# A change to a kernel

A Trainium2 kernel in raw Bass. Each change is traced through the code before it is run; then its result is given, and at the end why.

## The inputs

From the reference program:

~~~python
D_MODEL = 1024
BATCH = 1
SEQ = 512
DEPTH = 1
PLE_DIM = 256
D_CONV = 512
CONV_A_WIDTH = 3
N_HEADS = 4
HEAD_K = 128
HEAD_V = 128
D_DN_K = N_HEADS * HEAD_K
D_DN_V = N_HEADS * HEAD_V
CONV_DN_WIDTH = 3
CHUNK = 64
D_FF = 4 * D_MODEL
EPS = 1e-6
SPLITS = (D_CONV, D_CONV, D_CONV, 2 * D_DN_K + D_DN_V, D_DN_V,
          N_HEADS, N_HEADS, N_HEADS, N_HEADS, D_MODEL, D_MODEL)
D_IN_PROJ = sum(SPLITS)
kernel_name = "hybrid_gated_conv_deltanet_encoder_block"
_drawn_inputs = setup_inputs
def setup_inputs(seed: int = 0) -> dict:
    key = jax.random.key(seed)
    ks = jax.random.split(key, 24)
    L = DEPTH
    f32 = jnp.float32
    def dense(k, fan_in, fan_out):
        return jax.random.normal(k, (L, fan_in, fan_out), f32) * fan_in ** -0.5
    def gain(k, n):
        return 1.0 + 0.02 * jax.random.normal(k, (L, n), f32)
    a_log_f = jnp.log(jax.random.uniform(ks[5], (L, N_HEADS), f32, 1.0, 16.0))
    a_log_b = jnp.log(jax.random.uniform(ks[6], (L, N_HEADS), f32, 1.0, 16.0))
    def dt_bias(k):
        u = jax.random.uniform(k, (L, N_HEADS), f32)
        dt = jnp.exp(u * (jnp.log(0.1) - jnp.log(0.001)) + jnp.log(0.001))
        return dt + jnp.log(-jnp.expm1(-dt))
    return {
        "x": jax.random.normal(ks[0], (BATCH, SEQ, D_MODEL), f32),
        "p": jax.random.normal(ks[1], (DEPTH, BATCH, SEQ, PLE_DIM), f32),
        "g_mix": gain(ks[2], D_MODEL),
        "w_in": dense(ks[3], D_MODEL, D_IN_PROJ),
        "conv_a": jax.random.normal(ks[4], (L, CONV_A_WIDTH, D_CONV), f32) * CONV_A_WIDTH ** -0.5,
        "conv_qkv": jax.random.normal(ks[7], (L, CONV_DN_WIDTH, 2 * D_DN_K + D_DN_V), f32) * CONV_DN_WIDTH ** -0.5,
        "a_log_f": a_log_f,
        "a_log_b": a_log_b,
        "dt_bias_f": dt_bias(ks[8]),
        "dt_bias_b": dt_bias(ks[9]),
        "g_dn_norm": gain(ks[10], HEAD_V),
        "w_a_out": dense(ks[11], D_CONV, D_MODEL),
        "w_dn_out": dense(ks[12], D_DN_V, D_MODEL),
        "w_o": dense(ks[13], D_MODEL, D_MODEL),
        "g_ffn": gain(ks[14], D_MODEL),
        "w_ff1": dense(ks[15], D_MODEL, D_FF),
        "w_ff2": dense(ks[16], D_FF, D_MODEL),
        "g_ple": gain(ks[17], D_MODEL),
        "w_ple_gate": dense(ks[18], D_MODEL, D_MODEL),
        "w_ple_proj": dense(ks[19], PLE_DIM, D_MODEL),
        "g_final": 1.0 + 0.02 * jax.random.normal(ks[20], (D_MODEL,), f32),
    }
def setup_inputs(seed=0):
    import zlib
    import numpy as np
    out = dict(_drawn_inputs(seed))
    spreads = {}
    factors = {'g_mix': 2.929,
     'a_log_f': 24.317,
     'g_dn_norm': 35.199,
     'g_ffn': 13.674,
     'g_ple': 200.0,
     'g_final': 25.949,
     'dt_bias_f': 51.32,
     'w_ple_gate': 24.48,
     'p': 8.0,
     'w_ple_proj': 8.0}
    for name, (base, spread) in spreads.items():
        noise = np.random.default_rng([zlib.crc32(name.encode()), seed]).standard_normal(out[name].shape)
        drawn = base * np.exp(spread * noise) if base else spread * noise
        out[name] = __import__('jax').numpy.asarray(drawn.astype(out[name].dtype))
    for name, factor in factors.items():
        out[name] = (out[name] * factor).astype(out[name].dtype)
    return out
~~~

## The kernel

This version passes the check below. Parts that the changes do not touch are left out, as marked.

~~~python
from contextlib import ExitStack
import numpy as np
import concourse.bass as bass
from concourse import mybir
ALU = mybir.AluOpType
ACT = mybir.ActivationFunctionType
F32 = mybir.dt.float32
F32R = mybir.dt.float32r
BF16 = mybir.dt.bfloat16
P = 128
TOK = 512
D = 1024
KD = D // P
H = 4
NC = TOK // P
LEVELS = 7
D_FF = 4 * D
EPS = 1e-6
DIRS = 2
SLAB = 2048
UNITS = 16
S_PP = 0
S_K, S_Q, S_V = 1, 3, 5
S_BXC = 7
S_WA = 13
S_GA = 15
S_Z = 19
S_GD = 21
S_WD = 25
S_WO = 27
S_FF = 31
FF_GROUPS = 4
FF_SLABS = 8
S_PG = S_FF + FF_GROUPS * FF_SLABS
N_SLABS = S_PG + 4
RING = 2
HI_PARTS, LO_PARTS = 2, 4
SQ = 3
C_GMIX, C_GFFN, C_GPLE, C_GFIN = 0, 8, 16, 24
C_CONVA = 32
C_CONVQ = C_CONVA + 12
C_GDN = C_CONVQ + 36
C_ALOG = C_GDN + 1
C_DTB = C_ALOG + 8
C_PARITY = C_DTB + 8
C_PICK = C_PARITY + 2 * LEVELS
C_W16 = C_PICK + H * H
N_COLS = C_W16 + KD * 16
def tiles_of(s):
    if s in (S_WA, S_WA + 1, S_WD, S_WD + 1):
        return 4
    return 8 if s == S_PP else 2
def first_tile(s):
    return sum(tiles_of(r) for r in range(s))
ORDER = [c for n in range(NC // 2) for c in (n, NC - 1 - n)]
DELTA = {}
def _put(unit, *what):
    DELTA.setdefault(unit, []).append(what)
# ... lines 59 to 80 left out
                           (7, "write", 0), (9, "write", 1)):
        _put(_b + _at, _what, _n, _d)
def chunk_of(n, d):
    return n if d == 0 else NC - 1 - n
def pair(n, d):
    return DIRS * n + d + 1
def added(r, k):
    return sum(KD - 2 + (q in (1, 2)) for q in range(r)) + max(k, 1)
def level(i, l):
    return i * LEVELS + l + 1
def upper(i, l):
    return i * (LEVELS - 1) + l
def encoder_block(nc, x_t, p_t, stream, cols_in, masks_in, levels_in, out, ple_kept):
    with ExitStack() as ctx:
        def sb(name, shape, dt=F32):
            return ctx.enter_context(nc.sbuf_tensor(name, shape, dt))
        def sem(name):
            return ctx.enter_context(nc.semaphore(name))
        raw = sb("raw", [P, RING, SLAB])
        w_hi = sb("w_hi", [P, RING, SLAB], F32R)
        w_lo = sb("w_lo", [P, RING, SLAB], F32R)
        act_hi = sb("act_hi", [P, KD, TOK], F32R)
        act_lo = sb("act_lo", [P, KD, TOK], F32R)
        cols = sb("cols", [P, N_COLS])
# ... lines 105 to 117 left out
        norm_t = sb("norm_t", [P, 6, NC * H])
        KB = 256
        arena_stack = ExitStack()
        arena = arena_stack.enter_context(nc.sbuf_tensor("arena", [P, 118 * KB], F32))
        def carve(start_kb, *shape):
            flat = arena[:, start_kb * KB:start_kb * KB + int(np.prod(shape))]
            names = " ".join(f"a{i}" for i in range(len(shape)))
            sizes = {f"a{i}": shape[i] for i in range(1, len(shape))}
            return flat.rearrange(f"p ({names}) -> p {names}", **sizes) if len(shape) > 1 else flat
# ... lines 127 to 172 left out
        h_t = carve(64, KD, TOK)
        relu_t = carve(80, 2, TOK)
        hid_f = carve(84, 2, TOK)
        rb = carve(88, TOK)
        acc = carve(90, TOK)
        sq_t = carve(92, SQ, TOK)
        ple = carve(32, KD, TOK)
        sig_p = carve(48, 2, TOK)
# ... lines 181 to 190 left out
        ident, incl_f, incl_b, strict_f, strict_b, ones = (masks[:, i, :] for i in range(6))
# ... lines 192 to 195 left out
        dense = ctx.enter_context(nc.psum_tensor("dense", [P, 4, TOK], F32))
        extra = ctx.enter_context(nc.psum_tensor("extra", [P, 4, TOK], F32))
        cols_in_s, masks_in_s, levels_in_s = sem("cols_landed"), sem("masks_landed"), sem("levels_landed")
        x_in_s = [sem(f"x_landed{i}") for i in range(4)]
        x2_in_s, p_in_s, out_s = sem("x_again_landed"), sem("p_landed"), sem("out_stored")
        raw_s = [sem(f"raw_landed{i}") for i in range(RING)]
        hi_s, lo_s, tile_s = sem("w_hi_made"), sem("w_lo_made"), sem("tile_done")
        read_s = [sem(f"tile_read{i}") for i in range(4)]
        sq_s, acc_s, sqsum_s = sem("square_made"), sem("square_added"), sem("squares_summed")
        ms_s, root_s, col_s = sem("mean_made"), sem("root_made"), sem("rstd_made")
        rbps_s, rb_s = sem("rstd_spread"), sem("rstd_copied")
# ... lines 207 to 229 left out
        hp_s = sem("ple_added")
        hh_s, hf_s, hl_s = sem("hid_hi_made"), sem("hid_squared"), sem("hid_lo_made")
        ph_s, pl_s, gp_s = sem("p_hi_made"), sem("p_lo_made"), sem("ple_gate")
        spill_s, ple_in_s = sem("ple_stored"), sem("ple_landed")
        gain_s, fin_s, finp_s = sem("final_gain"), sem("final_made"), sem("final_made_by_pool")
# ... lines 235 to 237 left out
        assert FF_T0 % 4 == 0 and FF_SLABS % RING == 0
        def bank(u):
            return dense[:, u % 4, :]
        def split_view(t, s, nk=KD):
            return t[:, s % RING, :].rearrange("p (k n) -> p k n", k=nk)
        def conv_col(i, tap):
            at = C_CONVQ + tap * 3 * H + (i + H if i < H else i - H if i < 2 * H else i)
            return cols[:, at:at + 1]
        def over_heads(m):
            return m.unsqueeze(1).broadcast_to([P, H, P])
        def heads_of(flat):
            return flat.rearrange("p (h n) -> p h n", h=H)
        def part(t, slot, q, parts):
            return t[:, slot, q * SLAB // parts:(q + 1) * SLAB // parts]
        def scan_banks(n, d):
            return (0, 1) if n > 0 and d == 0 else (2, 3)
        def slot_of(n, d):
            return d if n > 0 else 0
        def wait_read(eng, u):
            eng.wait_ge(read_s[u % 4], u // 4 + 1)
        def tile_ends(s, j):
            nk = UNITS // tiles_of(s)
            return j // nk if j % nk == nk - 1 else None
        block = ctx.enter_context(nc.Block())
        @block.sync
        def _(sp):
            sp.dma_start(p_in, p_t).then_inc(p_in_s, 16)
            sp.dma_start(raw[:, 0, :], stream[0]).then_inc(raw_s[0], 16)
            for i in range(4):
                sp.dma_start(x_in[:, 2 * i:2 * i + 2, :], x_t[:, 2 * i:2 * i + 2, :]).then_inc(x_in_s[i], 16)
            sp.dma_start(masks[:], masks_in).then_inc(masks_in_s, 16)
            sp.dma_start(raw[:, 1, :], stream[1]).then_inc(raw_s[1], 16)
            sp.dma_start(cols[:], cols_in).then_inc(cols_in_s, 16)
            sp.dma_start(lmask[:], levels_in).then_inc(levels_in_s, 16)
            def slab_pair(i):
                for r in range(RING):
                    sp.wait_ge(lo_s, i * (RING * LO_PARTS) + LO_PARTS * (r + 1 - RING))
                    sp.dma_start(raw[:, r, :], stream[bass.ds(i * RING + r, 1)].rearrange("s p n -> p (s n)"))\
                      .then_inc(raw_s[r], 16)
            before_x = S_WD // RING + 1
            with sp.Fori(1, before_x) as i:
                slab_pair(i)
            sp.wait_ge(otr_s, H)
            sp.dma_start(h_t, x_t).then_inc(x2_in_s, 16)
            with sp.Fori(before_x, N_SLABS // RING) as i:
                slab_pair(i)
            for s in range(N_SLABS // RING * RING, N_SLABS):
                sp.wait_ge(lo_s, LO_PARTS * (s + 1 - RING))
                sp.dma_start(raw[:, s % RING, :], stream[s]).then_inc(raw_s[s % RING], 16)
            for done, count, at, n in ((fin_s, 2, 0, 2), (finp_s, 1, 5, 1), (fin_s, 4, 2, 2), (finp_s, 2, 6, 1),
                                       (fin_s, 5, 4, 1), (finp_s, 3, 7, 1)):
                sp.wait_ge(done, count)
                sp.dma_start(out[:, at:at + n, :], h_t[:, at:at + n, :]).then_inc(out_s, 16)
            sp.wait_ge(out_s, 16 * 6)
            sp.wait_ge(spill_s, 32)
        @block.tensor
        def _(pe):
            mm = nc.tensor.matmul
            def three(o, wh, wl, ah, al, first, last):
                mm(o, wh, ah, start=first, stop=False)
                mm(o, wh, al, start=False, stop=False)
                return mm(o, wl, ah, start=False, stop=last)
            def unit(s, j, src):
# ... lines 301 to 303 left out
                if j == 0:
                    pe.wait_ge(hi_s, HI_PARTS * (s + 1))
                    pe.wait_ge(lo_s, LO_PARTS * (s + 1))
                u = first_tile(s) + m
                if k == 0 and u >= 4:
                    pe.wait_ge(read_s[u % 4], u // 4)
                ah, al = src
                last = three(bank(u), wh[:, k, m * P:(m + 1) * P], wl[:, k, m * P:(m + 1) * P],
                             ah[:, k, :], al[:, k, :], k == 0, k == nk - 1)
                if k == nk - 1:
                    last.then_inc(tile_s, 1)
            def norm_total(r, a, sq):
                alone = r in (0, 3)
                pe.wait_ge(acc_s, added(r, KD - 1 - alone))
                for c in range(NC):
                    ins = mm(extra[:, c, 0:1], a[:, c * P:(c + 1) * P], ones[:, 0:1], start=True, stop=not alone)
                if alone:
                    pe.wait_ge(sq_s, (r + 1) * KD)
                    for c in range(NC):
                        ins = mm(extra[:, c, 0:1], sq[:, (KD - 1) % SQ, c * P:(c + 1) * P], ones[:, 0:1],
                                 start=False, stop=True)
                ins.then_inc(sqsum_s, 1)
            def norm_spread(r):
                pe.wait_ge(col_s, r + 1)
                for c in range(NC):
                    last = mm(extra[:, 0, c * P:(c + 1) * P], norm_t[:, 3, c:c + 1].broadcast_to([P, P]), ident,
                              start=True, stop=True)
                last.then_inc(rbps_s, 1)
            def small_projection():
                pe.wait_ge(w16h_s, 1)
                pe.wait_ge(w16l_s, 1)
                wh = w16_hi[:].rearrange("p (k n) -> p k n", k=KD)
                wl = w16_lo[:].rearrange("p (k n) -> p k n", k=KD)
                for k in range(KD):
                    last = three(extra[0:16, 1, :], wh[:, k, :], wl[:, k, :], act_hi[:, k, :], act_lo[:, k, :],
                                 k == 0, k == KD - 1)
                last.then_inc(ba_s, 1)
            def turn_projection():
                pe.wait_ge(bat_s, 1)
                for c in range(NC):
                    last = nc.tensor.transpose(extra[:, 1, 16 * c:16 * c + 16], ba_t[0:16, c * P:(c + 1) * P],
                                               ident[0:16, 0:16])
                last.then_inc(batr_s, 1)
            def gate_sums():
                pe.wait_ge(g_s, 1)
                for q, lhs in enumerate((incl, strict, (ones, ones))):
                    for d in range(DIRS):
                        at = (q * DIRS + d) * NC * H
                        last = mm(extra[:, 1, at:at + NC * H].rearrange("p (c h) -> p c h", c=NC),
                                  lhs[d], gate[:, :, d * H:(d + 1) * H], start=True, stop=True)
                last.then_inc(gsum_s, 1)
            def square_sums(h):
                if h == 0:
                    pe.wait_ge(kcopy_s, 4)
                pe.wait_ge(qsquare_s, h + 1)
                mm(extra[0:H, 3, :], cols[:, C_PICK + H * h:C_PICK + H * (h + 1)], sq_q[:, h % 2, :],
                   start=h == 0, stop=h == H - 1).then_inc(ss_s, 1)
            def turn_squares():
                pe.wait_ge(qrow_s, 1)
                for c in range(NC):
                    last = nc.tensor.transpose(extra[:, 3, c * H:(c + 1) * H], q_rows[0:H, c * P:(c + 1) * P],
                                               ident[0:H, 0:H])
                last.then_inc(qturn_s, 1)
# ... lines 367 to 380 left out
            def qkv_aux(i):
                h = i % H
                if i < H:
                    to_tokens(i, k_t, h)
                elif i < 2 * H:
                    square_sums(h)
                else:
                    to_tokens(i - H, v_t, h)
            def heads(o, lhs, rhs):
                for h in range(H):
                    last = mm(o[:, h * P:(h + 1) * P], lhs(h), rhs(h), start=True, stop=True)
                return last
            def decay_sums(i):
                pe.wait_ge(gm_s, i + 1)
                pe.wait_ge(gb_s, i + 1)
                if i == 0:
                    pe.wait_ge(nf_s, KD)
                else:
                    pe.wait_ge(vm_s, upper(i - 1, LEVELS - 1))
                mm(extra[:, 0, :], strict[0], gate_f.rearrange("p h n -> p (h n)"), start=True, stop=False)
                mm(extra[:, 0, :], strict[1], gate_b.rearrange("p h n -> p (h n)"), start=False, stop=True)\
                    .then_inc(dsum_s, 1)
# ... lines 403 to 416 left out
            def level_ax(i, l):
                pe.wait_ge(y_s, upper(i, l))
                if l == 1:
                    pe.wait_ge(p_s, i + 1)
                else:
                    pe.wait_ge(vm_s, upper(i, l - 1))
                heads(extra[:, 0, :], lambda h: a_t[:, h, :], lambda h: y[:, h, :]).then_inc(v_s, 1)
            def level_xax(i, l):
                pe.wait_ge(vm_s, upper(i, l))
                pe.wait_ge(z_s, upper(i, l))
                pe.wait_ge(xt_s, level(i, l - 1))
                heads(extra[:, 1, :], lambda h: z_t[:, h, :], lambda h: ax[:, h, :]).then_inc(xvx_s, 1)
            def turn(i, l):
                pe.wait_ge(xu_s, level(i, l))
                src = inv_t[:, ORDER[i]] if l == 0 else inv
                for h in range(H):
                    last = nc.tensor.transpose(extra[:, 1, h * P:(h + 1) * P], src[:, h, :], ident)
                last.then_inc(turn_s, 1)
            def scan_read(n, d):
                t = slice(chunk_of(n, d) * P, (chunk_of(n, d) + 1) * P)
                b_r, b_o = scan_banks(n, d)
                pe.wait_ge(st_s, pair(n - 1, d))
                pe.wait_ge(oadd_s, pair(n - 1, d))
                if (n, d) == (1, 0):
                    pe.wait_ge(xt_s, level(NC - 1, LEVELS - 1))
                heads(extra[:, b_r, :], lambda h: k_t[:, h, t], lambda h: state[:, d, h, :])
                heads(extra[:, b_o, :], lambda h: q_t[:, h, t], lambda h: state[:, d, h, :]).then_inc(sread_s, 1)
            def scan_solve(n, d):
                pe.wait_ge(trix_s, pair(n, d))
                if n > 0:
                    pe.wait_ge(r_s, pair(n - 1, d))
                elif d == 0:
                    pe.wait_ge(vcopy_s, 4)
                else:
                    pe.wait_ge(st_s, pair(0, 0))
                heads(extra[:, scan_banks(n, d)[0], :], lambda h: tri_x[slot_of(n, d)][:, h, :],
                      lambda h: r_buf[:, d, h, :] if n > 0 else v_tok[:, chunk_of(n, d), h, :]).then_inc(xr_s, 1)
# ... lines 454 to 467 left out
            def delta(what, *at):
                if what in ("decay", "kk", "qk", "ax", "xax", "turn", "read", "solve", "write"):
                    {"decay": decay_sums, "kk": lambda i: products(i, 0), "qk": lambda i: products(i, 1),
                     "ax": level_ax, "xax": level_xax, "turn": turn, "read": scan_read, "solve": scan_solve,
                     "write": scan_write}[what](*at)
# ... lines 473 to 516 left out
            def ff_group(i, first):
                for b in range(FF_SLABS):
                    pe.wait_ge(hi_s, i * (HI_PARTS * FF_SLABS) + HI_PARTS * (S_FF + b + 1))
                    pe.wait_ge(lo_s, i * (LO_PARTS * FF_SLABS) + LO_PARTS * (S_FF + b + 1))
                    wh, wl = split_view(w_hi, S_FF + b), split_view(w_lo, S_FF + b)
                    ah, al = f_src if b < FF_SLABS // 2 else hid_src
                    for m in range(2):
                        u = 2 * b + m
                        pe.wait_ge(read_s[u % 4], i * 4 + (FF_T0 + u) // 4)
                        for k in range(KD):
                            if first and u == 0:
                                pe.wait_ge(nhi_s, 2 * KD + k + 1)
                                pe.wait_ge(nlo_s, KD // 2 + KD + k + 1)
                            if u == FF_SLABS:
                                pe.wait_ge(hh_s, i * 8 + (k + 1))
                                pe.wait_ge(hl_s, i * 8 + (k + 1))
                            last = three(bank(u), wh[:, k, m * P:(m + 1) * P], wl[:, k, m * P:(m + 1) * P],
                                         ah[:, k, :], al[:, k, :], k == 0, k == KD - 1)
                        last.then_inc(tile_s, 1)
                        if first and u == 0:
                            norm_total(1, acc, sq_t)
                        if first and u == 1:
                            norm_spread(1)
            ff_group(0, True)
            with pe.Fori(1, FF_GROUPS) as i:
                ff_group(i, False)
            for s in range(S_PG, N_SLABS):
                for j in range(UNITS):
                    if s == S_PG and j < KD:
                        pe.wait_ge(nhi_s, 3 * KD + j + 1)
                        pe.wait_ge(nlo_s, KD // 2 + 2 * KD + j + 1)
                    unit(s, j, n_src)
                    if (s, j) == (S_PG, 7):
                        norm_total(2, acc, sq_t)
                    if (s, j) == (S_PG, 12):
                        norm_spread(2)
            norm_total(3, acc, sq_t)
            norm_spread(3)
        @block.scalar
        def _(act):
            A = nc.scalar.activation
            def split_hi(s, q):
                if q == 0:
                    act.wait_ge(raw_s[s % RING], 16 * (s // RING + 1))
                    if s >= RING:
                        act.wait_ge(tile_s, first_tile(s - RING + 1))
                A(part(w_hi, s % RING, q, HI_PARTS), part(raw, s % RING, q, HI_PARTS), ACT.Copy).then_inc(hi_s, 1)
            def square(r, k, sq, src):
                if k >= SQ:
                    act.wait_ge(acc_s, added(r, k - SQ))
                elif r > 1:
                    act.wait_ge(sqsum_s, r)
                A(sq[:, k % SQ, :], src, ACT.Square).then_inc(sq_s, 1)
            def norm_root(r):
                act.wait_ge(ms_s, r + 1)
                A(norm_t[:, 1, 0:NC], norm_t[:, 0, 0:NC], ACT.Sqrt).then_inc(root_s, 1)
            def norm_copy(r):
                act.wait_ge(rbps_s, r + 1)
                A(rb, extra[:, 0, :], ACT.Copy).then_inc(rb_s, 1)
            def qkv_tile(i):
                u = first_tile(S_K) + i
                act.wait_ge(tile_s, u + 1)
                A(conv_t[:, i % 2, :], bank(u), ACT.Copy, scale=conv_col(i, 1)).then_inc(tap_s, 1)
                wait_read(act, u)
                to = (k_t, q_t, v_t)[i // H][:, i % H, :]
                A(to, conv_t[:, i % 2, :], ACT.Silu).then_inc(silu_s, 1)
                if H <= i < 2 * H:
                    h = i - H
                    act.wait_ge(silu_s, i + 1)
                    if h > 1:
                        act.wait_ge(ss_s, h - 1)
                    A(sq_q[:, h % 2, :], to, ACT.Square).then_inc(qsquare_s, 1)
            def delta(what, i, l=0):
                if what == "gates" and l == 1:
# ... lines 591 to 679 left out
            def keep(k):
                act.wait_ge(tile_s, k + 1)
                A(ple_out[k // 4][:, k % 4, :], bank(k), ACT.Copy).then_inc(read_s[k % 4], 1)
                if k % 4 == 3:
                    for u in range(k - 3, k + 1):
                        wait_read(act, u)
                    act.dma_start(ple_kept[:, k - 3:k + 1, :], ple_out[k // 4]).then_inc(spill_s, 16)
# ... lines 687 to 745 left out
            def ff_group(i, first, last):
                for b in range(FF_SLABS):
                    r = (S_FF + b + 1) % RING
                    act.wait_ge(raw_s[r], i * (16 * FF_SLABS // RING) + 16 * ((S_FF + b + 1) // RING + 1))
                    act.wait_ge(tile_s, i * 16 + (FF_T0 + 2 * b))
                    for q in range(HI_PARTS):
                        A(part(w_hi, r, q, HI_PARTS), part(raw, r, q, HI_PARTS), ACT.Copy).then_inc(hi_s, 1)
                    if first and b == 0:
                        norm_root(1)
                        norm_copy(1)
                    if b < FF_SLABS // 2:
                        for m in range(2):
                            u = 2 * b + m
                            act.wait_ge(read_s[u % 4], i * 4 + ((FF_T0 + u) // 4 + 1))
                            if not first:
                                act.wait_ge(tile_s, i * 16 + FF_T0)
                            A(hid_hi[:, 2 * b + m, :], relu_t[:, m, :], ACT.Square).then_inc(hh_s, 1)
                            if not first or b > 0:
                                act.wait_ge(hl_s, i * 8 + (2 * b + m - 1))
                            A(hid_f[:, m, :], relu_t[:, m, :], ACT.Square).then_inc(hf_s, 1)
                    elif last:
                        for m in range(2):
                            u = 2 * b + m
                            k = u - 8
                            act.wait_ge(read_s[u % 4], i * 4 + ((FF_T0 + u) // 4 + 1))
                            A(act_hi[:, k, :], h_t[:, k, :], ACT.Copy, scale=cols[:, C_GPLE + k:C_GPLE + k + 1])\
                                .then_inc(nhi_s, 1)
                            square(2, k, sq_t, h_t[:, k, :])
# ... lines 774 to 776 left out
            ff_group(FF_GROUPS - 1, False, True)
            act.wait_ge(tile_s, first_tile(S_PG))
            act.wait_ge(spill_s, 32)
            act.dma_start(ple, ple_kept).then_inc(ple_in_s, 16)
            norm_root(2)
            for q in range(HI_PARTS):
                split_hi(S_PG + 1, q)
            norm_copy(2)
            for s in range(S_PG, N_SLABS):
                if S_PG < s < N_SLABS - 1:
                    for q in range(HI_PARTS):
                        split_hi(s + 1, q)
                for m in range(2):
                    i = 2 * (s - S_PG) + m
                    wait_read(act, first_tile(s) + m)
                    A(sig_p[:, m, :], sig_p[:, m, :], ACT.Sigmoid).then_inc(gp_s, 1)
                    act.wait_ge(hp_s, i + 1)
                    square(3, i, sq_t, h_t[:, i, :])
            norm_root(3)
            act.wait_ge(sq_s, 4 * KD)
            for k in range(5, KD):
                A(h_t[:, k, :], h_t[:, k, :], ACT.Copy, scale=cols[:, C_GFIN + k:C_GFIN + k + 1]).then_inc(gain_s, 1)
            norm_copy(3)
        @block.vector
        def _(dve):
            V = nc.vector
            steps = [0]
            def link(ins):
                steps[0] += 1
                ins.then_inc(dv_s, 1)
                dve.wait_ge(dv_s, steps[0])
            def split_lo(s, q):
                dve.wait_ge(hi_s, HI_PARTS * s + q * HI_PARTS // LO_PARTS + 1)
                V.tensor_tensor(part(w_lo, s % RING, q, LO_PARTS), part(raw, s % RING, q, LO_PARTS),
                                part(w_hi, s % RING, q, LO_PARTS).bitcast(F32), ALU.subtract).then_inc(lo_s, 1)
            def rsqrt_steps(x, root, t, to):
                link(V.reciprocal(root, root))
                link(V.tensor_tensor(t, root, root, ALU.mult))
                link(V.scalar_tensor_tensor(t, t, -0.5, x, ALU.mult, ALU.mult))
                return V.scalar_tensor_tensor(to, t, 1.5, root, ALU.add, ALU.mult)
            def norm_rstd(r):
                dve.wait_ge(sqsum_s, r + 1)
                V.tensor_scalar(norm_t[:, 0, 0:NC], extra[:, :, 0:1].rearrange("p c o -> p (c o)"), 1.0 / D, EPS,
                                ALU.mult, ALU.add).then_inc(ms_s, 1)
                dve.wait_ge(root_s, r + 1)
                x, root, t, to = (norm_t[:, i, 0:NC] for i in range(4))
                rsqrt_steps(x, root, t, to).then_inc(col_s, 1)
            def qkv_tile(i):
                u = first_tile(S_K) + i
                dve.wait_ge(tap_s, i + 1)
                c = conv_t[:, i % 2, :]
                link(V.scalar_tensor_tensor(c[:, 1:TOK], bank(u)[:, 0:TOK - 1], conv_col(i, 0), c[:, 1:TOK],
                                            ALU.mult, ALU.add))
                V.scalar_tensor_tensor(c[:, 0:TOK - 1], bank(u)[:, 1:TOK], conv_col(i, 2), c[:, 0:TOK - 1],
                                       ALU.mult, ALU.add).then_inc(read_s[u % 4], 1)
            def merged_lo(i):
                dve.wait_ge(nhi_s, KD + i + 1)
                V.tensor_tensor(act_lo[:, i, :], mg_f[:, i % 2, :], act_hi[:, i, :].bitcast(F32), ALU.subtract)\
                    .then_inc(nlo_s, 1)
            def finish_tile(s, m):
# ... lines 837 to 839 left out
                elif s < S_WA:
                    g, what = divmod(s - S_BXC, 3)
                    i = 2 * g + m
                    if what == 1:
                        dve.wait_ge(tile_s, u + 1)
                        wait_read(dve, first_tile(s - 1) + m)
                        V.tensor_tensor(bx[:, m, :], b_sb[:, m, :], bank(u), ALU.mult).then_inc(read_s[u % 4], 1)
                        wait_read(dve, u)
                        if g:
# ... lines 849 to 889 left out
            def spread(col):
                return col.unsqueeze(2).broadcast_to([P, col.shape[1], P])
            def norm_lo(k):
                dve.wait_ge(nhi_s, k + 1)
                V.tensor_tensor(act_lo[:, k, :], n_f[:, k % 4, :], act_hi[:, k, :].bitcast(F32), ALU.subtract)\
                    .then_inc(nlo_s, 1)
# ... lines 896 to 942 left out
            def blocks(i, l):
                for h in range(H):
                    c = ORDER[i] * H + h
                    last = V.scalar_tensor_tensor(y[:, h, :], inv[:, h, :], c_lvl[:, l, c:c + 1], tri[l],
                                                  ALU.mult, ALU.mult)
                last.then_inc(y_s, 1)
            def make_k(i):
                dve.wait_ge(kk_s, i + 1)
                dve.wait_ge(dexp_s, i + 1)
                link(V.tensor_tensor(a_t, heads_of(extra[:, 1, :]), decay, ALU.mult))
                for h in range(H):
                    c = ORDER[i] * H + h
                    last = V.scalar_tensor_tensor(y[:, h, :], a_t[:, h, :], c_lvl[:, 0, c:c + 1], off[0],
                                                  ALU.mult, ALU.mult)
                link(last)
                V.tensor_tensor(inv_t[:, ORDER[i]], over_heads(ident), y, ALU.subtract).then_inc(xu_s, 1)
            def make_p(i):
                dve.wait_ge(qk_s, i + 1)
                V.tensor_tensor(qk[:, ORDER[i]], heads_of(extra[:, 0, :]), decay, ALU.mult).then_inc(p_s, 1)
                if i == 0:
                    dve.wait_ge(ecol_s, 1)
                    link(V.tensor_scalar(neg_run[:], e_cols[:, 0], -1.0, None, ALU.mult))
                    for d in range(DIRS):
                        link(V.tensor_tensor(c1_end[:, :, d, :], c1[:, :, d, :], e_cols[:, 1, d], ALU.mult))
            def turned(i, l):
                if l == 0:
                    dve.wait_ge(xt_s, level(i, 0))
                    dve.wait_ge(xu_s, level(i, 0))
                    blocks(i, 1)
            def mask_ax(i, l):
                dve.wait_ge(v_s, upper(i, l))
                V.tensor_tensor(ax, heads_of(extra[:, 0, :]), over_heads(off[l]), ALU.mult).then_inc(vm_s, 1)
            def update_inverse(i, l):
                dve.wait_ge(xvx_s, upper(i, l))
                V.tensor_tensor(inv, inv, heads_of(extra[:, 1, :]), ALU.subtract).then_inc(xu_s, 1)
                if l < LEVELS - 1:
                    dve.wait_ge(xu_s, level(i, l))
                    blocks(i, l + 1)
# ... lines 981 to 1017 left out
            def delta(what, *at):
                if what in ("make_k", "make_p", "turn", "ax", "xax", "read", "write"):
                    {"make_k": make_k, "make_p": make_p, "turn": turned, "ax": mask_ax, "xax": update_inverse,
                     "read": scan_read, "write": scan_write}[what](*at)
            def output_norm():
                dve.wait_ge(ac_s, NC * H + 2)
                dve.wait_ge(qsq_s, 1)
                link(V.tensor_scalar(norm_t[:, 5, :], q_sq[:], EPS, EPS * P, ALU.add, ALU.mult))
                V.scalar_tensor_tensor(norm_t[:, 0, :], o_sq[:], 1.0 / P, norm_t[:, 5, :], ALU.mult, ALU.add)\
                    .then_inc(omean_s, 1)
                dve.wait_ge(oroot_s, 1)
                x, root, t, to = (norm_t[:, i, :] for i in range(4))
                link(rsqrt_steps(x, root, t, to))
                flat = o_acc.rearrange("p c h n -> p (c h) n")
                V.tensor_tensor(flat, flat, spread(norm_t[:, 3, :]), ALU.mult).then_inc(onorm_s, 1)
# ... lines 1033 to 1104 left out
            def ff_group(i, first, last):
                for b in range(FF_SLABS):
                    r = (S_FF + b + 1) % RING
                    for q in range(LO_PARTS):
                        dve.wait_ge(hi_s, i * (HI_PARTS * FF_SLABS)
                                    + (HI_PARTS * (S_FF + b + 1) + q * HI_PARTS // LO_PARTS + 1))
                        V.tensor_tensor(part(w_lo, r, q, LO_PARTS), part(raw, r, q, LO_PARTS),
                                        part(w_hi, r, q, LO_PARTS).bitcast(F32), ALU.subtract).then_inc(lo_s, 1)
                    if first and b == 0:
                        norm_rstd(1)
                        dve.wait_ge(rb_s, 1)
                    for m in range(2):
                        u = 2 * b + m
                        dve.wait_ge(tile_s, i * 16 + (FF_T0 + u + 1))
                        if b < FF_SLABS // 2:
                            if not first or b > 0:
                                dve.wait_ge(hf_s, i * 8 + (u - 1))
                            V.scalar_tensor_tensor(relu_t[:, m, :], bank(u), 0.0, rb, ALU.max, ALU.mult)\
                                .then_inc(read_s[u % 4], 1)
                            dve.wait_ge(hf_s, i * 8 + (u + 1))
                            V.tensor_tensor(hid_lo[:, u, :], hid_f[:, m, :], hid_hi[:, u, :].bitcast(F32), ALU.subtract)\
                                .then_inc(hl_s, 1)
                        else:
                            k = u - 8
                            V.tensor_tensor(h_t[:, k, :], h_t[:, k, :], bank(u), ALU.add).then_inc(read_s[u % 4], 1)
                            if last:
                                dve.wait_ge(nhi_s, 3 * KD + k + 1)
                                V.scalar_tensor_tensor(act_lo[:, k, :], h_t[:, k, :],
                                                       cols[:, C_GPLE + k:C_GPLE + k + 1],
                                                       act_hi[:, k, :].bitcast(F32), ALU.mult, ALU.subtract)\
                                    .then_inc(nlo_s, 1)
# ... lines 1136 to 1138 left out
            ff_group(FF_GROUPS - 1, False, True)
            norm_rstd(2)
            for q in range(LO_PARTS):
                split_lo(S_PG + 1, q)
            dve.wait_ge(rb_s, 2)
            dve.wait_ge(ple_in_s, 16)
            for s in range(S_PG, N_SLABS):
                if S_PG < s < N_SLABS - 1:
                    for q in range(LO_PARTS):
                        split_lo(s + 1, q)
                for m in range(2):
                    i = 2 * (s - S_PG) + m
                    u = first_tile(s) + m
                    dve.wait_ge(tile_s, u + 1)
                    V.tensor_tensor(sig_p[:, m, :], bank(u), rb, ALU.mult).then_inc(read_s[u % 4], 1)
                    dve.wait_ge(gp_s, i + 1)
                    link(V.tensor_tensor(sig_p[:, m, :], sig_p[:, m, :], ple[:, i, :], ALU.mult))
                    V.tensor_tensor(h_t[:, i, :], h_t[:, i, :], sig_p[:, m, :], ALU.add).then_inc(hp_s, 1)
            norm_rstd(3)
            dve.wait_ge(rb_s, 3)
            for k in range(5):
                V.scalar_tensor_tensor(h_t[:, k, :], h_t[:, k, :], cols[:, C_GFIN + k:C_GFIN + k + 1], rb,
                                       ALU.mult, ALU.mult).then_inc(fin_s, 1)
        @block.gpsimd
        def _(pool):
            G = nc.gpsimd
            def delta(what, i, l=0):
                if what == "gates" and l == 0:
                    if i == 0:
                        pool.wait_ge(g_s, 1)
                    else:
                        pool.wait_ge(dsum_s, i)
                    for h in range(H):
                        last = G.tensor_scalar(gate_f[:, h, :], incl[0], gate[:, ORDER[i], h:h + 1], None, ALU.mult)
                    last.then_inc(gm_s, 1)
                if what == "turn" and l < LEVELS - 1:
                    if l == 0:
                        pool.wait_ge(xu_s, level(i, 0))
                        pool.wait_ge(p_s, i + 1)
                    else:
                        pool.wait_ge(xt_s, level(i, l))
                    G.tensor_tensor(z_t, inv_t[:, ORDER[i]], over_heads(tri[l + 1]), ALU.mult).then_inc(z_s, 1)
                if what == "tri":
                    n, d = i, l
                    slot, sign = slot_of(n, d), 1 - 2 * d
                    keep = dict(compare_op=ALU.is_ge, fill=0.0, base=0, pattern=[[0, H], [sign, P]],
                                channel_multiplier=-sign)
                    pool.wait_ge(xt_s, level(ORDER.index(chunk_of(n, d)), LEVELS - 1))
                    if (n, d) == (1, 1):
                        pool.wait_ge(xt_s, level(NC - 1, LEVELS - 1))
                    elif n > 1 or d == 1 or n == 1:
                        before = pair(0, 0) if n == 0 else pair(0, 1) if n == 1 else pair(n - 1, d)
                        pool.wait_ge(xr_s, before)
                        pool.wait_ge(in_s, before)
                    G.affine_select(out=tri_x[slot], in_=inv_t[:, chunk_of(n, d)], **keep).then_inc(trix_s, 1)
                    G.affine_select(out=tri_qk[slot], in_=qk[:, chunk_of(n, d)], **keep).then_inc(triqk_s, 1)
            for k in range(1, KD, 2):
                pool.wait_ge(nhi_s, k + 1)
                G.tensor_tensor(act_lo[:, k, :], n_f[:, k % 4, :], act_hi[:, k, :].bitcast(F32), ALU.subtract)\
                    .then_inc(nlp_s, 1)
            for at in sorted(DELTA):
                for step in DELTA[at]:
                    delta(*step)
            for i in range(KD):
                wait_read(pool, first_tile(S_WD) + i)
                pool.wait_ge(sigau_s, i + 1)
                G.tensor_tensor(mg_f[:, i % 2, :], mg_f[:, i % 2, :], mixed[:, i, :], ALU.add).then_inc(mg_s, 1)
            for r in range(1, 4):
                for k in range(1, KD - (r == 3)):
                    pool.wait_ge(sq_s, r * KD + k + 1)
                    if k > 1:
                        pool.wait_ge(acc_s, added(r, k - 1))
                    elif r > 1:
                        pool.wait_ge(sqsum_s, r)
                    G.tensor_tensor(acc, sq_t[:, 0, :] if k == 1 else acc, sq_t[:, k % SQ, :], ALU.add)\
                        .then_inc(acc_s, 1)
            pool.wait_ge(rb_s, 3)
            for k in range(5, KD):
                pool.wait_ge(gain_s, k - 4)
                G.tensor_tensor(h_t[:, k, :], h_t[:, k, :], rb, ALU.mult).then_inc(finp_s, 1)
def _slabs(w, nk, width):
    rows, n = w.shape
    return w.reshape(nk, P, n // width, width).transpose(2, 1, 0, 3).reshape(n // width, P, nk * width)
def _features(a):
    return np.ascontiguousarray(a.T.reshape(-1, P, TOK).transpose(1, 0, 2))
def _masks():
    i = np.arange(P)
    row, col = i[:, None], i[None, :]
    m = np.stack([row == col, row <= col, row >= col, row > col, row < col, row >= 0 * col], axis=1)
    same = [row >> l == col >> l for l in range(LEVELS + 1)]
    levels = [same[l + 1] & ~same[l] for l in range(LEVELS)]
    for l in range(1, LEVELS):
        levels.append(same[l] & np.where(row >> l & 1, row <= col, row >= col))
    return m.astype(np.float32), np.stack(levels, axis=1)
def kernel(**inputs):
# ... lines 1234 to 1240 left out
    gd_at = ga_at + D
    def part(at, n):
        return _slabs(w_in[:, at:at + n], KD, 256)
    bxc = [part(at + 256 * g, 256) for g in range(2) for at in (b_at, x_at, c_at)]
# ... lines 1245 to 1254 left out
    cols = np.zeros((P, N_COLS), np.float32)
    def put(at, m):
        cols[:, at:at + m.shape[1]] = m
# ... lines 1258 to 1264 left out
    for at, f, b in ((C_ALOG, "a_log_f", "a_log_b"), (C_DTB, "dt_bias_f", "dt_bias_b")):
# ... lines 1266 to 1269 left out
    put(C_PICK, np.broadcast_to(np.eye(H, dtype=np.float32).reshape(1, H * H), (P, H * H)))
# ... lines 1271 to 1275 left out
    args = [nc.dram_tensor(n, v.shape, mybir.dt.from_np(v.dtype), kind="ExternalInput").ap()
            for n, v in arrays.items()]
    args.append(nc.dram_tensor("out_t", (P, KD, TOK), F32, kind="ExternalOutput").ap())
    args.append(nc.dram_tensor("ple_kept", (P, KD, TOK), F32, kind="Internal").ap())
# ... lines 1280 to 1283 left out
~~~

## The check

Each version is built for the chip and then run in the instruction-level simulator with its race detector on. The run must end, and the outputs must be finite and agree with the reference within bounds. A version can fail by a data race, a semaphore race, a deadlock, NaN or inf, wrong values, a read of memory that it has not written, or a refusal by the build. The simulator fills memory that was never written with NaN and refuses most reads of bytes that still belong to an earlier tile.

## Change 1, to the kernel above

~~~diff
--- before.py
+++ after.py
@@ -84,6 +84,12 @@
     return n if d == 0 else NC - 1 - n
 def pair(n, d):
     return DIRS * n + d + 1
+HALF = TOK // 2
+T_LAST = first_tile(N_SLABS - 1)
+def chunks_of(r):
+    return range(NC) if r < 3 else range(NC // 2 * (r - 3), NC // 2 * (r - 2))
+def tokens_of(r):
+    return slice(chunks_of(r)[0] * P, (chunks_of(r)[-1] + 1) * P)
 def added(r, k):
     return sum(KD - 2 + (q in (1, 2)) for q in range(r)) + max(k, 1)
 def level(i, l):
@@ -258,6 +264,8 @@
         def tile_ends(s, j):
             nk = UNITS // tiles_of(s)
             return j // nk if j % nk == nk - 1 else None
+        def spread_bank(r):
+            return 2 if r == 4 else 0
         block = ctx.enter_context(nc.Block())
         @block.sync
         def _(sp):
@@ -284,11 +292,12 @@
             for s in range(N_SLABS // RING * RING, N_SLABS):
                 sp.wait_ge(lo_s, LO_PARTS * (s + 1 - RING))
                 sp.dma_start(raw[:, s % RING, :], stream[s]).then_inc(raw_s[s % RING], 16)
-            for done, count, at, n in ((fin_s, 2, 0, 2), (finp_s, 1, 5, 1), (fin_s, 4, 2, 2), (finp_s, 2, 6, 1),
-                                       (fin_s, 5, 4, 1), (finp_s, 3, 7, 1)):
-                sp.wait_ge(done, count)
-                sp.dma_start(out[:, at:at + n, :], h_t[:, at:at + n, :]).then_inc(out_s, 16)
-            sp.wait_ge(out_s, 16 * 6)
+            for half in range(2):
+                t = slice(half * HALF, (half + 1) * HALF)
+                for done, count, at, n in ((fin_s, 3, 0, 3), (finp_s, 1, 5, 1), (fin_s, 5, 3, 2), (finp_s, 3, 6, 2)):
+                    sp.wait_ge(done, half * (5 if done is fin_s else 3) + count)
+                    sp.dma_start(out[:, at:at + n, t], h_t[:, at:at + n, t]).then_inc(out_s, 16)
+            sp.wait_ge(out_s, 16 * 8)
             sp.wait_ge(spill_s, 32)
         @block.tensor
         def _(pe):
@@ -313,20 +322,21 @@
                 if k == nk - 1:
                     last.then_inc(tile_s, 1)
             def norm_total(r, a, sq):
-                alone = r in (0, 3)
-                pe.wait_ge(acc_s, added(r, KD - 1 - alone))
-                for c in range(NC):
+                alone = [] if r in (1, 2) else [KD - 1] if r == 0 else [KD - 2, KD - 1]
+                pe.wait_ge(acc_s, added(min(r, 3), KD - 1 - len(alone)))
+                for c in chunks_of(r):
                     ins = mm(extra[:, c, 0:1], a[:, c * P:(c + 1) * P], ones[:, 0:1], start=True, stop=not alone)
                 if alone:
-                    pe.wait_ge(sq_s, (r + 1) * KD)
-                    for c in range(NC):
-                        ins = mm(extra[:, c, 0:1], sq[:, (KD - 1) % SQ, c * P:(c + 1) * P], ones[:, 0:1],
-                                 start=False, stop=True)
+                    pe.wait_ge(sq_s, (r + 1) * KD if r == 0 else 4 * KD + 2 * (r - 3))
+                for k in alone:
+                    for c in chunks_of(r):
+                        ins = mm(extra[:, c, 0:1], sq[:, k % SQ, c * P:(c + 1) * P], ones[:, 0:1],
+                                 start=False, stop=k == alone[-1])
                 ins.then_inc(sqsum_s, 1)
             def norm_spread(r):
                 pe.wait_ge(col_s, r + 1)
-                for c in range(NC):
-                    last = mm(extra[:, 0, c * P:(c + 1) * P], norm_t[:, 3, c:c + 1].broadcast_to([P, P]), ident,
+                for c in chunks_of(r):
+                    last = mm(extra[:, spread_bank(r), c * P:(c + 1) * P], norm_t[:, 3, c:c + 1].broadcast_to([P, P]), ident,
                               start=True, stop=True)
                 last.then_inc(rbps_s, 1)
             def small_projection():
@@ -540,7 +550,7 @@
             ff_group(0, True)
             with pe.Fori(1, FF_GROUPS) as i:
                 ff_group(i, False)
-            for s in range(S_PG, N_SLABS):
+            for s in range(S_PG, N_SLABS - 1):
                 for j in range(UNITS):
                     if s == S_PG and j < KD:
                         pe.wait_ge(nhi_s, 3 * KD + j + 1)
@@ -550,8 +560,25 @@
                         norm_total(2, acc, sq_t)
                     if (s, j) == (S_PG, 12):
                         norm_spread(2)
-            norm_total(3, acc, sq_t)
-            norm_spread(3)
+            for q in range(4):
+                half, m = divmod(q, 2)
+                u = T_LAST + q
+                t = slice(half * HALF, (half + 1) * HALF)
+                if q == 0:
+                    pe.wait_ge(hi_s, HI_PARTS * N_SLABS)
+                    pe.wait_ge(lo_s, LO_PARTS * N_SLABS)
+                pe.wait_ge(read_s[u % 4], u // 4)
+                for k in range(KD):
+                    wh, wl = split_view(w_hi, N_SLABS - 1), split_view(w_lo, N_SLABS - 1)
+                    last = three(bank(u)[:, 0:HALF], wh[:, k, m * P:(m + 1) * P], wl[:, k, m * P:(m + 1) * P],
+                                 act_hi[:, k, t], act_lo[:, k, t], k == 0, k == KD - 1)
+                    if (q, k) == (3, KD - 2):
+                        norm_spread(3)
+                last.then_inc(tile_s, 1)
+                if q == 2:
+                    norm_total(3, acc, sq_t)
+            norm_total(4, acc, sq_t)
+            norm_spread(4)
         @block.scalar
         def _(act):
             A = nc.scalar.activation
@@ -569,10 +596,11 @@
                 A(sq[:, k % SQ, :], src, ACT.Square).then_inc(sq_s, 1)
             def norm_root(r):
                 act.wait_ge(ms_s, r + 1)
-                A(norm_t[:, 1, 0:NC], norm_t[:, 0, 0:NC], ACT.Sqrt).then_inc(root_s, 1)
+                at = slice(chunks_of(r)[0], chunks_of(r)[-1] + 1)
+                A(norm_t[:, 1, at], norm_t[:, 0, at], ACT.Sqrt).then_inc(root_s, 1)
             def norm_copy(r):
                 act.wait_ge(rbps_s, r + 1)
-                A(rb, extra[:, 0, :], ACT.Copy).then_inc(rb_s, 1)
+                A(rb[:, tokens_of(r)], extra[:, spread_bank(r), tokens_of(r)], ACT.Copy).then_inc(rb_s, 1)
             def qkv_tile(i):
                 u = first_tile(S_K) + i
                 act.wait_ge(tile_s, u + 1)
@@ -782,8 +810,8 @@
             for q in range(HI_PARTS):
                 split_hi(S_PG + 1, q)
             norm_copy(2)
-            for s in range(S_PG, N_SLABS):
-                if S_PG < s < N_SLABS - 1:
+            for s in range(S_PG, N_SLABS - 1):
+                if S_PG < s:
                     for q in range(HI_PARTS):
                         split_hi(s + 1, q)
                 for m in range(2):
@@ -792,11 +820,29 @@
                     A(sig_p[:, m, :], sig_p[:, m, :], ACT.Sigmoid).then_inc(gp_s, 1)
                     act.wait_ge(hp_s, i + 1)
                     square(3, i, sq_t, h_t[:, i, :])
-            norm_root(3)
-            act.wait_ge(sq_s, 4 * KD)
-            for k in range(5, KD):
-                A(h_t[:, k, :], h_t[:, k, :], ACT.Copy, scale=cols[:, C_GFIN + k:C_GFIN + k + 1]).then_inc(gain_s, 1)
+            def gain(k, t):
+                A(h_t[:, k, t], h_t[:, k, t], ACT.Copy, scale=cols[:, C_GFIN + k:C_GFIN + k + 1]).then_inc(gain_s, 1)
+            act.wait_ge(sq_s, 4 * KD - 2)
+            gain(5, slice(0, TOK))
+            for q in range(4):
+                half, m = divmod(q, 2)
+                t = slice(half * HALF, (half + 1) * HALF)
+                wait_read(act, T_LAST + q)
+                A(sig_p[:, m, t], sig_p[:, m, t], ACT.Sigmoid).then_inc(gp_s, 1)
+                act.wait_ge(hp_s, KD - 2 + q + 1)
+                act.wait_ge(acc_s, added(3, KD - 2 + m - SQ))
+                A(sq_t[:, (KD - 2 + m) % SQ, t], h_t[:, KD - 2 + m, t], ACT.Square).then_inc(sq_s, 1)
+                if q == 1:
+                    norm_root(3)
+                    act.wait_ge(sq_s, 4 * KD)
+                    gain(6, t)
+                    gain(7, t)
             norm_copy(3)
+            norm_root(4)
+            act.wait_ge(sq_s, 4 * KD + 2)
+            gain(6, t)
+            gain(7, t)
+            norm_copy(4)
         @block.vector
         def _(dve):
             V = nc.vector
@@ -816,10 +862,11 @@
                 return V.scalar_tensor_tensor(to, t, 1.5, root, ALU.add, ALU.mult)
             def norm_rstd(r):
                 dve.wait_ge(sqsum_s, r + 1)
-                V.tensor_scalar(norm_t[:, 0, 0:NC], extra[:, :, 0:1].rearrange("p c o -> p (c o)"), 1.0 / D, EPS,
+                at = slice(chunks_of(r)[0], chunks_of(r)[-1] + 1)
+                x, root, t, to = (norm_t[:, i, at] for i in range(4))
+                V.tensor_scalar(x, extra[:, at, 0:1].rearrange("p c o -> p (c o)"), 1.0 / D, EPS,
                                 ALU.mult, ALU.add).then_inc(ms_s, 1)
                 dve.wait_ge(root_s, r + 1)
-                x, root, t, to = (norm_t[:, i, 0:NC] for i in range(4))
                 rsqrt_steps(x, root, t, to).then_inc(col_s, 1)
             def qkv_tile(i):
                 u = first_tile(S_K) + i
@@ -1142,8 +1189,8 @@
                 split_lo(S_PG + 1, q)
             dve.wait_ge(rb_s, 2)
             dve.wait_ge(ple_in_s, 16)
-            for s in range(S_PG, N_SLABS):
-                if S_PG < s < N_SLABS - 1:
+            for s in range(S_PG, N_SLABS - 1):
+                if S_PG < s:
                     for q in range(LO_PARTS):
                         split_lo(s + 1, q)
                 for m in range(2):
@@ -1154,11 +1201,26 @@
                     dve.wait_ge(gp_s, i + 1)
                     link(V.tensor_tensor(sig_p[:, m, :], sig_p[:, m, :], ple[:, i, :], ALU.mult))
                     V.tensor_tensor(h_t[:, i, :], h_t[:, i, :], sig_p[:, m, :], ALU.add).then_inc(hp_s, 1)
-            norm_rstd(3)
-            dve.wait_ge(rb_s, 3)
-            for k in range(5):
-                V.scalar_tensor_tensor(h_t[:, k, :], h_t[:, k, :], cols[:, C_GFIN + k:C_GFIN + k + 1], rb,
-                                       ALU.mult, ALU.mult).then_inc(fin_s, 1)
+            def finish(half):
+                t = slice(half * HALF, (half + 1) * HALF)
+                dve.wait_ge(rb_s, 3 + half)
+                for k in range(5):
+                    V.scalar_tensor_tensor(h_t[:, k, t], h_t[:, k, t], cols[:, C_GFIN + k:C_GFIN + k + 1], rb[:, t],
+                                           ALU.mult, ALU.mult).then_inc(fin_s, 1)
+            for q in range(4):
+                half, m = divmod(q, 2)
+                u, k = T_LAST + q, KD - 2 + m
+                t = slice(half * HALF, (half + 1) * HALF)
+                dve.wait_ge(tile_s, u + 1)
+                V.tensor_tensor(sig_p[:, m, t], bank(u)[:, 0:HALF], rb[:, t], ALU.mult).then_inc(read_s[u % 4], 1)
+                dve.wait_ge(gp_s, KD - 2 + q + 1)
+                link(V.tensor_tensor(sig_p[:, m, t], sig_p[:, m, t], ple[:, k, t], ALU.mult))
+                V.tensor_tensor(h_t[:, k, t], h_t[:, k, t], sig_p[:, m, t], ALU.add).then_inc(hp_s, 1)
+                if q == 1:
+                    norm_rstd(3)
+            finish(0)
+            norm_rstd(4)
+            finish(1)
         @block.gpsimd
         def _(pool):
             G = nc.gpsimd
@@ -1204,7 +1266,7 @@
                 pool.wait_ge(sigau_s, i + 1)
                 G.tensor_tensor(mg_f[:, i % 2, :], mg_f[:, i % 2, :], mixed[:, i, :], ALU.add).then_inc(mg_s, 1)
             for r in range(1, 4):
-                for k in range(1, KD - (r == 3)):
+                for k in range(1, KD - 2 * (r == 3)):
                     pool.wait_ge(sq_s, r * KD + k + 1)
                     if k > 1:
                         pool.wait_ge(acc_s, added(r, k - 1))
@@ -1212,10 +1274,12 @@
                         pool.wait_ge(sqsum_s, r)
                     G.tensor_tensor(acc, sq_t[:, 0, :] if k == 1 else acc, sq_t[:, k % SQ, :], ALU.add)\
                         .then_inc(acc_s, 1)
-            pool.wait_ge(rb_s, 3)
-            for k in range(5, KD):
-                pool.wait_ge(gain_s, k - 4)
-                G.tensor_tensor(h_t[:, k, :], h_t[:, k, :], rb, ALU.mult).then_inc(finp_s, 1)
+            for half in range(2):
+                pool.wait_ge(rb_s, 3 + half)
+                for k in range(5, KD):
+                    pool.wait_ge(gain_s, 1 if k == 5 else k - 4 + 2 * half)
+                    t = slice(half * HALF, (half + 1) * HALF)
+                    G.tensor_tensor(h_t[:, k, t], h_t[:, k, t], rb[:, t], ALU.mult).then_inc(finp_s, 1)
 def _slabs(w, nk, width):
     rows, n = w.shape
     return w.reshape(nk, P, n // width, width).transpose(2, 1, 0, 3).reshape(n // width, P, nk * width)
~~~

### Trace

1. Hunks in order.
- Helpers: HALF=256, T_LAST, `chunks_of`, `tokens_of`, `spread_bank` (extra bank 2 for r=4, else 0).
- Sync: final stores become eight half-token DMAs on fin_s, finp_s and out_s.
- PE: `norm_total` and `norm_spread` work by chunks. The last slab becomes four half-width tiles in dense banks, with norms 3 and 4 interleaved.
- ACT: `norm_root` and `norm_copy` by range. The last slab is four quarters on sig_p, sq_t, gp_s, sq_s and gain_s.
- DVE: `norm_rstd` by range, four quarters, `finish(half)`.
- Pool: r=3 adds stop at k=5. Final multiplies go by halves.

2. Constants. N_SLABS = 31+32+4 = 67. T_LAST sums 66 slabs: 8 + 4·4 + 61·2 = 146. `first_tile(S_PG)` = 140. `chunks_of(3)` = 0,1 and `chunks_of(4)` = 2,3; tokens are 0:256 and 256:512. For r<3 the ranges remain 0:4, so earlier norms keep their extents.

3. Dense banks. Tiles 146..149 use banks 2,3,0,1.
- PE waits `read_s[u % 4], u // 4`: 36, 36, 37, 37. Bank 2 held tiles 2..142, which is 36 tiles. Bank 0 held 0..144, which is 37. Each wait is exactly the previous reader's count.
- ACT's `wait_read` wants 37, 37, 38, 38, each incremented by DVE's sig_p multiply of that quarter. DVE waits tile_s 147..150, and PE increments once per quarter.

4. Weights of slab 66. The ACT and DVE loops now run s=63,64,65 and split s+1 for 64 and 65, so 65 and 66 are still made. PE waits hi_s 134 and lo_s 268, the full totals. Slot 66%2=0 is read through `split_view(w_hi, N_SLABS - 1)`. The activation waits belonged to slab 63 and remain there. The moving operand is 256 columns, and the output is 1 KiB inside one bank.

5. Do the square counts fit? After i=5, sq_s = 24+6 = 30; q=0..3 give 31..34.
- `norm_total(3)` wants 32, `norm_total(4)` wants 34.
- acc_s: added(3,k) = 6+7+7+k = 20+k. Pool adds k=1..5 and ends at 25; both totals wait added(3,5)=25.
- For r=0, alone=[7] gives added(0,6), the former value; for r=1,2 it is added(r,7), also the former value.
- Pool's k=5 add waits sq_s 30, which is reached before any quarter.

6. sq_t reuse. k=6 uses slot 0 and k=7 slot 1. Slot 0 last held k=3, and ACT waits added(3,3)=23; slot 1 held k=4, with wait 24. At q=2 ACT writes slot 0 columns 256:512; PE reads columns 0:256 for `norm_total(3)`. The bytes are disjoint. acc is not rewritten after 25, so total 4 may read its second half late.

7. Can the interleaving deadlock?
- ACT at q=1 squares (sq_s=32), then `norm_root(3)` waits ms_s 4. DVE after q=1 waits sqsum_s 4.
- PE computes q=2, whose only slot wait is tile 144, then `norm_total(3)` with sq_s 32 already coming. DVE gives ms_s, ACT gives root_s, DVE gives col_s 4.
- PE's `norm_spread(3)`, inside q=3 after k=6, waits col_s 4, which depends on nothing from q=3.
- ACT then does gains 6 and 7, handles q=2,3, and reaches `norm_copy(3)`. DVE's `finish(0)` waits rb_s 3 from it.
- `norm_rstd(4)` gives ms_s 5 for `norm_root(4)`, which stands after `norm_copy(3)`. PE's total 4 needs only sq_s 34. The chain ends.

8. Does the inserted spread damage the open accumulation of q=3? That group is in dense bank 1; the spread starts groups in extra bank 0. The Trainium skill says a first matmul clears has-written bits only in its own bank and quadrants. Inside `norm_total`, banks 0 and 1 each get one start, then k=6 and k=7 accumulate with `start=False`. Other banks' starts between them are harmless.

9. Collisions in extra.
- DVE `norm_rstd(3)` reads banks 0,1; the spread into bank 0 follows through col_s 4.
- ACT's copy reads bank 0 while PE's total 4 writes banks 2,3, which explains `spread_bank`.
- DVE `norm_rstd(4)` reads banks 2,3 after sqsum_s 5; the spread into bank 2 waits col_s 5, and ACT's copy waits rbps_s 5.
- Total 3 writing bank 0 against `norm_copy(2)`: DVE waited rb_s 2 before tile 140's read, and PE needed that read for tile 144.

10. rb and norm_t. `norm_copy(3)` writes rb[:,0:256], perhaps while DVE q=2,3 use rb[:,256:512]: disjoint. Quarters 0 and 1 finished reading the first half, since ACT waited their read_s. `norm_copy(4)` writes the second half after ACT waited reads 148 and 149. Pool reads only the first half meanwhile. norm_t columns 0:2 and 2:4 are separate, so `norm_rstd(4)` does not touch spread 3's operand; spread 2's reads precede sqsum_s 4 on PE.

11. sig_p. q=0 overwrites half of i=4's buffer. DVE waited gp_s 6, which ACT issued after hp_s 5. q=1 follows i=5 through gp_s 7, issued after hp_s 6. The quarters wait gp_s 7..10 and hp_s 7..10, matching one increment each. The product-to-add dependency is held by `link`.

12. h_t, gains and stores.
- `gain(5)` waits sq_s 30, after its square was made. Gains 6,7 of half 0 wait 32; those after the loop use the last t (half 1) and wait 34.
- gain_s is 1, then 2,3, then 4,5. Pool waits 1,2,3, then 1,4,5: matched.
- ACT's gain on half 1 and Pool's multiply on half 0 are disjoint.
- Stores wait fin_s 3,5,8,10 and finp_s 1,3,4,6. Tiles 0:3, 3:5, 5 and 6:8 cover all eight per half, and out_s ends at 128.
- rb_s is 3 after norm 3 and 4 after norm 4, as `rb_s, 3 + half` expects.

13. The body of `unit` is partly left out, but slab 66 no longer uses it; slabs 63..65 call it as before. No new Pool operand lies in PSUM, and no buffer was added.

14. Weighing. No count, bank or byte range was found unordered. The riskiest new access is `norm_copy(3)` rewriting rb while DVE still multiplies by it in q=2,3; `rb[:, tokens_of(r)]` confines it to the other half. Next is the spread inside q=3, fed by col_s 4, which needs only q=2. The expectation is a pass.

Verdict before the run: it passes the check (chance of passing: 93 in 100).

### Result

The version passed the check.

## Why change 1 passed

A near version failed with a data race:

~~~text
RaceCondition: Single-core race (core 0)
WRITE(arena) without proper synchronization with prior op READ(arena) which is Pool instruction #90, but this WRITE is only synchronized with Pool instructions through #89.
Prior Instruction I-6764 :  PL TensorTensor wait:S[square_added]>=22 out=[dt.float32@arena_set+23040:[[30208, 128], [1, 512]]] in=[dt.float32@arena_set+23040:[[30208, 128], [1, 512]], dt.float32@arena_set+23552:[[30208, 128], [1, 512]]] op=AluOpType.add  update:S[square_added]++1
[cut]
~~~

From that version to this one:

~~~diff
--- before.py
+++ after.py
@@ -831,4 +831,5 @@
                 A(sig_p[:, m, t], sig_p[:, m, t], ACT.Sigmoid).then_inc(gp_s, 1)
                 act.wait_ge(hp_s, KD - 2 + q + 1)
+                act.wait_ge(acc_s, added(3, KD - 2 + m - SQ))
                 A(sq_t[:, (KD - 2 + m) % SQ, t], h_t[:, KD - 2 + m, t], ACT.Square).then_inc(sq_s, 1)
                 if q == 1:
@@ -1216,5 +1217,5 @@
                 link(V.tensor_tensor(sig_p[:, m, t], sig_p[:, m, t], ple[:, k, t], ALU.mult))
                 V.tensor_tensor(h_t[:, k, t], h_t[:, k, t], sig_p[:, m, t], ALU.add).then_inc(hp_s, 1)
-                if q == 2:
+                if q == 1:
                     norm_rstd(3)
             finish(0)
@@ -1277,5 +1278,5 @@
                 pool.wait_ge(rb_s, 3 + half)
                 for k in range(5, KD):
-                    pool.wait_ge(gain_s, max(k - 4 + 2 * half, 1) if k > 5 else 1)
+                    pool.wait_ge(gain_s, 1 if k == 5 else k - 4 + 2 * half)
                     t = slice(half * HALF, (half + 1) * HALF)
                     G.tensor_tensor(h_t[:, k, t], h_t[:, k, t], rb[:, t], ALU.mult).then_inc(finp_s, 1)
~~~

The place most easily broken is the reuse of the three `sq_t` slots. In the last slab, ACT squares feature 6 into slot 6 % 3 = 0 while Pool may still be adding feature 3 from it. The added `act.wait_ge(acc_s, added(3, KD - 2 + m - SQ))` waits 23 for m = 0, which is the increment of that k = 3 add, and 24 for m = 1, that of the k = 4 add from slot 1.

The near version lacks this line. Its last earlier wait on that semaphore is in `square(3, 5, ...)`: `added(3, 2)` = 22, the k = 2 add. The message fits: the Pool add with `S[square_added]>=22` is k = 3. It reads offset 23040 = 90·256, `acc`, and 23552 = 92·256, slot 0. The write is synchronized through #89 but not #90. The writing instruction is cut, so the q = 0 Square is likely.

The deciding rule, from the message and the code, is that a slot's writer must be ordered after its last reader, here by a wait on that reader's increment.

The `if q == 1:` hunk matters separately. With `q == 2`, DVE would wait for `gp_s` 9 while ACT stood in `norm_root(3)` waiting for `ms_s` 4: a deadlock by the code. The near version contains that order too, but the message shown reports only the race. The `gain_s` expressions give equal values.

On a chip. No chip run of this version is shown, and a pass in the simulator leaves that open.

The trace in hindsight. The forecast was right. Step 6 decided it: slot 0 last held k=3 with wait 23, slot 1 held k=4 with wait 24, which is the reuse the near version left open. Step 7 rightly follows `norm_rstd(3)` after q=1, the other order that had to hold. Two pieces are false. The first is in step 9: "which explains `spread_bank`". `norm_total(4)` writes banks 2 and 3 whatever that helper returns, and spread 4 already follows `norm_copy(3)` through `root_s` 5. The recounted waits and totals in the other steps hold. The second is in steps 10 and 14, which let `norm_copy(3)` rewrite `rb` while DVE still multiplies by it in q=2,3. ACT reaches `norm_copy(3)` only after `wait_read` on tiles 148 and 149, so those multiplies are done, and that overlap cannot occur. Step 14 thus ranks a hazard that does not exist as riskiest, while the demonstrated hazard was `sq_t`. Step 13 rests partly on the left-out body of `unit`.

To carry over. When the tail of a loop over rotating slots is unrolled by hand, check that each new write still carries the wait on the slot's last reader that the shared helper made, and recompute its value. When engine steps are interleaved by quarter, check that matching norm steps sit after the same quarter on both engines.
